# A change to a kernel

A Trainium2 kernel in raw Bass. Each change is traced through the code before it is run; then its result is given, and at the end why.

## The inputs

From the reference program:

~~~python
D_MODEL = 1024
BATCH = 1
SEQ = 512
DEPTH = 1
HEAD_DIM = 64
SB_HEADS = 8
SA_HEADS = 8
SA_KV_HEADS = 2
IDX_HEADS = 8
IDX_DIM = 32
TOPK_MAX = 256
Q_BLOCK = 128
D_FF = 4 * D_MODEL
EPS = 1e-6
SB_W = SB_HEADS * HEAD_DIM
SA_QW = SA_HEADS * HEAD_DIM
SA_KVW = SA_KV_HEADS * HEAD_DIM
IDX_QW = IDX_HEADS * IDX_DIM
SPLIT_SIZES = (SB_W, SB_W, SB_W, SA_QW, SA_KVW, SA_KVW, IDX_QW, IDX_DIM, IDX_HEADS, D_MODEL, D_MODEL)
PROJ_W = SB_W * 3 + SA_QW + 2 * SA_KVW + IDX_QW + IDX_DIM + IDX_HEADS + 2 * D_MODEL
kernel_name = "hybrid_stickbreak_dsa_gated_block"
_drawn_inputs = setup_inputs
def setup_inputs(seed: int = 0) -> dict:
    key = jax.random.key(seed)
    ks = jax.random.split(key, 16)
    L = DEPTH
    def nrm(k, shape, fan_in):
        return jax.random.normal(k, shape, jnp.float32) * (fan_in ** -0.5)
    def gain(k, shape):
        return 1.0 + 0.02 * jax.random.normal(k, shape, jnp.float32)
    return {
        "x": jax.random.normal(ks[0], (BATCH, SEQ, D_MODEL), jnp.float32),
        "norm_mix": gain(ks[1], (L, D_MODEL)),
        "w_in": nrm(ks[2], (L, D_MODEL, PROJ_W), D_MODEL),
        "q_norm_sb": gain(ks[3], (L, HEAD_DIM)),
        "k_norm_sb": gain(ks[4], (L, HEAD_DIM)),
        "q_norm_sa": gain(ks[5], (L, HEAD_DIM)),
        "k_norm_sa": gain(ks[6], (L, HEAD_DIM)),
        "w_branch_sb": nrm(ks[7], (L, SB_W, D_MODEL), SB_W),
        "w_branch_sa": nrm(ks[8], (L, SA_QW, D_MODEL), SA_QW),
        "w_out": nrm(ks[9], (L, D_MODEL, D_MODEL), D_MODEL),
        "norm_mlp": gain(ks[10], (L, D_MODEL)),
        "w_ff1": nrm(ks[11], (L, D_MODEL, D_FF), D_MODEL),
        "w_ff2": nrm(ks[12], (L, D_FF, D_MODEL), D_FF),
    }
def setup_inputs(seed=0):
    import zlib
    import numpy as np
    out = dict(_drawn_inputs(seed))
    spreads = {}
    factors = {'q_norm_sb': 8.0, 'k_norm_sb': 8.0, 'q_norm_sa': 8.0, 'k_norm_sa': 8.0, 'norm_mlp': 3.367}
    for name, (base, spread) in spreads.items():
        noise = np.random.default_rng([zlib.crc32(name.encode()), seed]).standard_normal(out[name].shape)
        drawn = base * np.exp(spread * noise) if base else spread * noise
        out[name] = __import__('jax').numpy.asarray(drawn.astype(out[name].dtype))
    for name, factor in factors.items():
        out[name] = (out[name] * factor).astype(out[name].dtype)
    return out
~~~

## The kernel

This version passes the check below. Parts that the changes do not touch are left out, as marked.

~~~python
from contextlib import ExitStack
import concourse.bass as bass
from concourse import mybir
ALU = mybir.AluOpType
ACT = mybir.ActivationFunctionType
AX = mybir.AxisListType
F32 = mybir.dt.float32
F32R = mybir.dt.float32r
I32 = mybir.dt.int32
BF16 = mybir.dt.bfloat16
P = 128
S = 512
D = 1024
FF = 4 * D
TB = S // P
KD = D // P
HD = 64
SBH = 8
SAH, SAKV = 8, 2
GQ = SAH // SAKV
IXH, IXD = 8, 32
TOPK = min(256, S // 4)
EPS = 1e-6
MASKED = -1e30
TAKEN = -3e38
C_QSB, C_KSB, C_VSB, C_QSA, C_KVI = 0, 512, 1024, 1536, 2048
C_KW = 2560
C_GATE = 2600
RAW, CUT, SLAB = 4, 2, 2048
GROUPS = [C_KVI, C_QSB, C_KSB, C_QSA, C_VSB]
KVI, QSB, KSB, QSA, VSB = range(5)
SL_PROJ = 0
SL_GATE = SL_PROJ + 2 * len(GROUPS)
SL_BR = SL_GATE + 8
SL_OUT = SL_BR + 4
SL_FF = SL_OUT + 4
FG = 8
A11, S2, A12, S1, S4, S3, A22 = range(7)
HI = [A11, A12, S1, S2, S3, S4, A22]
LAST_BANK = [0, 1, 4, 5, 6, 7, 2, 3, 0]
OUT_PARTS = [(u % TB, 512 * (u // TB), 512 * (u // TB) + 512) for u in range(7)] + [(3, 512, 768), (3, 768, 1024)]
ZCOL = [0, 512, 1024, 896]
ZW = 1280
WARM = (4, 3)
def block_kernel(nc, x, norm_mix, w_in, q_norm_sb, k_norm_sb, q_norm_sa, k_norm_sa,
                 w_branch_sb, w_branch_sa, w_out, norm_mlp, w_ff1, w_ff2, out):
    ctx = ExitStack()
    with ctx:
        def sb(name, shape, dt, where=ctx):
            return where.enter_context(nc.sbuf_tensor(name, shape, dt))
        def sem(name):
            return ctx.enter_context(nc.semaphore(name))
        early = ExitStack()
        kv_sb = sb("kv_sb", [P, 2, 4, S], F32, early)
        kT_sb, v_sb = kv_sb[:, 0], kv_sb[:, 1]
        k_sa = sb("k_sa", [P, S], F32, early)
        v_sa = sb("v_sa", [P, TB, P], F32, early)
        lg = sb("lg", [P, 2, ZW], F32, early)
# ... lines 59 to 88 left out
        oT_sb = qo_sb[:, 0::2, :]
        qT_sa = sb("qT_sa", [P, 4, S], F32)
        ident = sb("ident", [P, P], F32)
        const_f = sb("const_f", [P, 3, P], F32)
# ... lines 93 to 114 left out
        def slot(j, n=1):
            return gates[:, j:j + n, :].rearrange("p a b -> p (a b)")
        x_tok = gates[:, 0:8, :].rearrange("p (m a) b -> p m (a b)", m=TB)
        xres = x_tok
        SQ = 8
# ... lines 120 to 128 left out
        b11, b12, b21, b22 = (r.rearrange("p (j n c) -> p n j c", j=2, n=2)[:, n] for r in raw_w for n in (0, 1))
        def pair(t):
            return t.rearrange("p (j c) -> p j c", j=2)
        t1, t2 = (pair(qT_sa[:, 2 * j:2 * j + 2, :].rearrange("p a b -> p (a b)")) for j in (0, 1))
        t3, t4 = pair(slot(10, 2)), t2
        right = {A11: b11, S2: t2, A12: b21, S1: t1, S4: b22, S3: t3, A22: t4}
        zsum = [slot(8), slot(9)]
        home3 = [(pair(cut3_hi[:, a:a + 1024]), pair(cut3_lo[:, a:a + 1024])) for a in (0, 1024)] + [
            (pair(home_hi[:, :]), pair(home_lo[:, :]))]
        home4 = [(pair(cut_hi[:, s, a:a + 1024]), pair(cut_lo[:, s, a:a + 1024])) for s in range(2) for a in (0, 1024)]
        home = [home3[j] for j in (1, 2, 0, 1, 2, 0, 2)]
        last_right = [b11, b21, b12, b22]
# ... lines 141 to 156 left out
        MOFF = [0, 128, 384, 768]
        topmask = [topm[:, MOFF[b]:MOFF[b] + (b + 1) * P] for b in range(TB)]
        weights = [gates[:, a:a + 3, :].rearrange("p a b -> p (a b)")[:, 0:ZW] for a in (8, 11)]
        sa_s = [lg_flat[:, j * S:(j + 1) * S] for j in range(4)]
        sa_bias = [qo_sb[:, 2 * j + 1, :] for j in range(4)]
        pT = [kv_sb[:, j].rearrange("p a b -> p (a b)").rearrange("p (g i r t) -> p g i r t", g=SAKV, i=4, r=2)
              for j in range(2)]
        ps = ctx.enter_context(nc.psum_tensor("ps", [P, 8 * S], F32))
        def bank(j, a=0, b=S):
            return ps[:, j * S + a:j * S + b]
# ... lines 167 to 222 left out
        tri_done = sem("tri_done")
# ... lines 224 to 231 left out
        bias_done = sem("bias_done")
        s_done = sem("s_done")
        smax_done = sem("smax_done")
        p_done = sem("p_done")
        pn_done = sem("pn_done")
# ... lines 237 to 270 left out
        def rows(w, r0, nk, c0, nc_):
            return w[r0:r0 + nk * P, c0:c0 + nc_].rearrange("(k p) c -> p k c", p=P)
        x_d = x[0]
        win, wsb, wsa, wout, wf1, wf2 = w_in[0], w_branch_sb[0], w_branch_sa[0], w_out[0], w_ff1[0], w_ff2[0]
        def slab_source(i):
            if i < SL_GATE:
                g, half = divmod(i - SL_PROJ, 2)
                return [(0, P, 4, rows(win, half * 512, 4, GROUPS[g], 512))]
            if i < SL_BR:
                return [(0, P, 8, rows(win, 0, 8, C_GATE + 256 * (i - SL_GATE), 256))]
            if i < SL_OUT:
# ... lines 282 to 285 left out
                return [(64 * g, 64, 4, wsa[256 * g:256 * g + 256, c0:c0 + 512].rearrange("(r d) c -> d r c", d=HD))
                        for g in range(SAKV)]
            n, half = divmod(i - SL_OUT, 2)
            return [(0, P, 4, rows(wout, half * 512, 4, n * 512, 512))]
        def slab_arrived(i):
            n = sum(len(slab_source(j)) for j in range(i % RAW, i + 1, RAW))
            return raw_in[i % RAW], 16 * n
        def slab_used(i):
            if i < SL_GATE:
                g, half = divmod(i - SL_PROJ, 2)
                return (proj_done, 4 * g + 4) if half or g == 0 else (half_done, g)
            if i < SL_BR:
                return gate_done, 2 * (i - SL_GATE) + 2
            if i < SL_OUT:
                return br_done, 4 * (i - SL_BR) + 4
            n, half = divmod(i - SL_OUT, 2)
            return (wo_done, 4 * n + 4) if half or n == 1 else (half_done, len(GROUPS))
        def ff_arrived(j, g):
            return raw_in[(SL_FF + j) % RAW], 16 * g + slab_arrived(SL_FF - RAW + j)[1] + 16
        def ff_slab(n, half):
            if isinstance(n, int) and n == 0 and half == 0:
                return cut3_hi[:, :], cut3_lo[:, :]
            return cut_hi[:, half, :], cut_lo[:, half, :]
        def prod_end(g, q):
            return 14 * g + 2 * q + 2
        def cut_slot(i, part, k, nk):
            w = SLAB // nk
            return part[:, i % CUT, k * w:(k + 1) * w]
        def act_cut(i, part=0, parts=1):
            if part == 0:
                nc.scalar.wait_ge(*slab_arrived(i))
                if i >= CUT:
                    nc.scalar.wait_ge(*slab_used(i - CUT))
            w = SLAB // parts
            cut = nc.scalar.activation(cut_slot(i, cut_hi, part, parts), raw[:, i % RAW, part * w:(part + 1) * w], ACT.Copy)
            if part == parts - 1:
                cut.then_inc(hi_done, 1)
        def dve_cut(i, part=0, parts=1):
            nc.vector.wait_ge(hi_done, i + 1)
            w = SLAB // parts
            cut = nc.vector.tensor_tensor(cut_slot(i, cut_lo, part, parts), raw[:, i % RAW, part * w:(part + 1) * w],
                                          cut_slot(i, cut_hi, part, parts).bitcast(F32), ALU.subtract)
            if part == parts - 1:
                cut.then_inc(lo_done, 1)
        def stationary_weights(i, k, nk, col, dst, rhs_hi, rhs_lo, start, stop):
            w_hi = cut_slot(i, cut_hi, k, nk)[:, col:col + P]
            w_lo = cut_slot(i, cut_lo, k, nk)[:, col:col + P]
            nc.tensor.matmul(dst, w_hi, rhs_hi, start=start, stop=False)
            nc.tensor.matmul(dst, w_hi, rhs_lo, start=False, stop=False)
            return nc.tensor.matmul(dst, w_lo, rhs_hi, start=False, stop=stop)
        def moving_weights(i, k, dst, l_hi, l_lo, start, stop):
            w_hi, w_lo = cut_slot(i, cut_hi, k, 4), cut_slot(i, cut_lo, k, 4)
            nc.tensor.matmul(dst, l_hi, w_hi, start=start, stop=False)
            nc.tensor.matmul(dst, l_hi, w_lo, start=False, stop=False)
            return nc.tensor.matmul(dst, l_lo, w_hi, start=False, stop=stop)
        def proj_bank(g, m):
            return (0, 1, 6, 7)[m] if g == VSB else m
        def gate_bank(f):
            return 6 if f == 0 or f >= 8 and f % 2 else 7
        def sa_head(n):
            r, g = divmod(n % 8, SAKV)
            return GQ * g + r
        block = ctx.enter_context(nc.Block())
        @block.sync
        def _(sp):
            def load(i):
                if i >= RAW:
                    sp.wait_ge(lo_done, i - RAW + 1)
                if i == RAW + 1:
                    sp.wait_ge(half_cut, 2)
                for p0, np_, nk, src in slab_source(i):
                    dst = raw[p0:p0 + np_, i % RAW, :].rearrange("p (k c) -> p k c", k=nk)
                    sp.dma_start(dst, src).then_inc(raw_in[i % RAW], 16)
            sp.dma_start(x_tok[:, 0, :], x_d[0:P, :]).then_inc(x_in[0], 16)
            def load_half(i, hf):
                dst = raw[:, i, :].rearrange("p (k c) -> p k c", k=4)
                sp.dma_start(dst[:, 2 * hf:2 * hf + 2, :], rows(win, 512 * i + 256 * hf, 2, GROUPS[KVI], 512)
                             ).then_inc(raw_in[i] if hf else half_in[i], 16)
            load_half(0, 0)
            sp.dma_start(x_tok[:, 1, :], x_d[P:2 * P, :]).then_inc(x_in[1], 16)
            load_half(0, 1)
            load_half(1, 0)
            load_half(1, 1)
            for m in range(2, TB):
                sp.dma_start(x_tok[:, m, :], x_d[m * P:(m + 1) * P, :]).then_inc(x_in[m], 16)
            for j, g in enumerate((q_norm_sb, k_norm_sb, q_norm_sa, k_norm_sa)):
                sp.dma_start(gain_rows[j:j + 1, :].rearrange("o (a b) -> o a b", b=HD),
                             g.unsqueeze(1).to_broadcast([1, 2, HD])).then_inc(gains_in, 16)
            sp.dma_start(kw_raw, rows(win, 0, 8, C_KW, 40)).then_inc(kw_in, 16)
            for i in range(2, 6):
                load(i)
            sp.wait_ge(kix_out, 1)
            for quad in range(4):
                p = slice(IXD * quad, IXD * quad + IXD)
                sp.dma_start(k_in[p, :], k_parts[quad % 2][0:IXD, :].bitcast(F32)).then_inc(ix_stacked, 16)
            sp.wait_ge(tr_out, 4)
            for quad in range(4):
                p = slice(IXD * quad, IXD * quad + IXD)
                for h in range(4):
                    sp.dma_start(q_in[p, h::4, :],
# ... lines 386 to 393 left out
            def load_f(n, half):
                j = (SL_FF + half) % RAW
                sp.dma_start(raw[:, j, :].rearrange("p (k c) -> p k c", k=8),
                             wf1[:, bass.ds(512 * n + 256 * half, 256)].rearrange("(k p) c -> p k c", p=P)
                             ).then_inc(raw_in[j], 16)
            def load_w(n, half):
                j = (SL_FF + 2 + half) % RAW
                sp.dma_start(raw[:, j, :].rearrange("p (j c) -> p j c", j=2),
                             wf2[bass.ds(512 * n, 512), :].rearrange("(j h p) c -> h p j c", h=2, p=P)[half]
                             ).then_inc(raw_in[j], 16)
# ... lines 404 to 413 left out
            def load_round(g, f0=True, rest=True):
                if f0:
                    sp.wait_ge(f_lo, 2 * g + 3)
                    load_f(g + 2, 0)
                if rest:
                    sp.wait_ge(r_lo, 7 * g + 1)
                    load_w(g + 1, 0)
                    if f0:
                        sp.wait_ge(f_lo, 2 * g + 4)
                        load_f(g + 2, 1)
                    sp.wait_ge(r_lo, 7 * g + 5)
                    load_w(g + 1, 1)
# ... lines 426 to 434 left out
        def _(pool):
            count = [0]
            def link(ins):
                count[0] += 1
                ins.then_inc(pool_self, 1)
                pool.wait_ge(pool_self, count[0])
            pool.memset(minus_half[:, :], -0.5)
            pool.memset(one_row, 1.0).then_inc(one_row_made, 1)
# ... lines 443 to 452 left out
            def rows_rsqrt(m):
                pool.wait_ge(row_sq, m + 1)
                link(pool.tensor_scalar(row_ms[:, m:m + 1], row_ss[:, m:m + 1], 1.0 / D, EPS, ALU.mult, ALU.add))
                pool.tensor_tensor(row_r[:, m:m + 1], row_ms[:, m:m + 1], minus_half[:, 0:1],
                                   ALU.pow).then_inc(row_ready, 1)
# ... lines 458 to 488 left out
            for n in range(32):
                b, w = n // 8, (n // 8 + 1) * P
                bias = sa_bias[n % 4][:, 0:w]
                if n == 4:
                    for i in range(SL_GATE + 2, SL_GATE + 5):
# ... lines 494 to 497 left out
                if n >= 4:
                    pool.wait_ge(smax_done, n - 3)
                if n % 8 == 0:
                    if b:
# ... lines 502 to 504 left out
                else:
                    pool.wait_ge(bias_done, n)
                    pool.tensor_scalar(bias, sa_bias[(n - 1) % 4][:, 0:w], 2.0 ** (sa_head(n - 1) - sa_head(n)), None,
                                       ALU.mult).then_inc(bias_done, 1)
            for f in range(8):
# ... lines 510 to 513 left out
            def left_low(g, q):
                pool.wait_ge(l_hi, 7 * g + HI.index(q) + 1)
                return pool.tensor_tensor(left_lo[:, q], left[q], left_hi[:, q].bitcast(F32), ALU.subtract).then_inc(l_lo, 1)
# ... lines 517 to 534 left out
            for c in range(4):
                pool.wait_ge(hid_hi, c + 1)
                pool.tensor_tensor(left_lo[:, c], pair(hid[:, c, :]), left_hi[:, c].bitcast(F32), ALU.subtract).then_inc(hid_lo, 1)
        @block.scalar
        def _(act):
            A = nc.scalar.activation
            def norm_square(m, src, junk):
                A(junk, src, ACT.Square, accum_out=row_ss[:, m:m + 1]).then_inc(row_sq, 1)
            def norm_hi(u, dst):
                m, hf = divmod(u % 8, 2)
                act.wait_ge(nt_done, u + 1)
                A(dst[:, 4 * hf:4 * hf + 4, m * P:(m + 1) * P],
                  bank(4 + u % 2).rearrange("p (a b) -> p a b", a=4), ACT.Copy).then_inc(nt_hi, 1)
            def act_half(i):
                act.wait_ge(half_in[i], 16)
                A(cut_slot(i, cut_hi, 0, 2), raw[:, i, 0:SLAB // 2], ACT.Copy).then_inc(half_hi, 1)
            act.dma_start(mix_row, norm_mix).then_inc(mix_row_in, 16)
            nc.scalar.preload_act_table_set("natural_log_exp_and_others")
            for m in range(TB):
# ... lines 554 to 557 left out
                if m == 0:
                    act_half(0)
                elif m == 1:
                    norm_hi(0, a_hi)
                    act.wait_ge(raw_in[0], 16)
# ... lines 563 to 579 left out
            def square(n):
                g, m = divmod(n, TB)
                act.wait_ge(proj_done, n + 1)
                if n >= 1:
                    act.wait_ge(ss_done, n)
                w = P if g == KVI else S
                A(slot(2)[:, 0:w], bank(m, 0, w), ACT.Square).then_inc(sq_done, 1)
            def turned(n):
                g, m = divmod(n, TB)
                act.wait_ge(tr_done, n + 1)
                b, t = 4 + n % 2, slice(m * P, (m + 1) * P)
                if g == KVI:
                    A(k_sa[:, t], bank(b, 0, P), ACT.Copy, scale=gain[:, 3:4])
                    A(q_parts[0][:, :, t], bank(b, P, 3 * P).rearrange("p (a b) -> p a b", a=2),
                      ACT.Copy).then_inc(qix_hi, 1)
                else:
                    dst, gj = {QSB: (q_sb, 0), KSB: (kT_sb, 1), QSA: (qT_sa, 2)}[g]
                    A(dst[:, :, t], bank(b).rearrange("p (a b) -> p a b", a=4), ACT.Copy,
                      scale=gain[:, gj:gj + 1]).then_inc(tr_out, 1)
            def index_start():
                act.wait_ge(wT_done, 1)
                A(w_tok[:, :, :], bank(7, 0, TB * IXH).rearrange("p (a b) -> p a b", a=TB), ACT.Copy,
                  scale=IXH ** -0.5).then_inc(w_ready, 1)
                act.wait_ge(ix_stacked, 20 * 16)
                A(q_stack[:, 0:4, :], q_in[:, 0:4, :], ACT.Copy).then_inc(ix_ready, 1)
            def index_relus(part, cut=None):
                for u in range(4 * part, 4 * part + 4):
                    w = (u // 8 + 2) * P
                    act.wait_ge(rel_done, u + 1)
                    if u >= 2:
                        act.wait_ge(score_done, u - 1)
                    A(rel[u % 2][:, 0:w], bank(6 + u % 2, 0, w), ACT.Relu, scale=IXD ** -0.5).then_inc(relu_done, 1)
                    if cut is not None:
                        act_cut(cut, u % 4, 4)
# ... lines 614 to 638 left out
            def zset(h):
                return ps[:, 3 * (h % 2) * S:3 * (h % 2) * S + ZW]
            def decay(h):
                act.wait_ge(z_done, h + 1)
                if h >= 2:
                    act.wait_ge(tri_done, h - 1)
                buf = lg[:, h % 2, :]
                A(buf, zset(h), ACT.Abs).then_inc(act_self, 1)
                act.wait_ge(act_self, 2 * h + 1)
                A(buf, buf, ACT.Exp, scale=-1.0).then_inc(act_self, 1)
            def log_of_decay(h):
                buf = lg[:, h % 2, :]
                act.wait_ge(act_self, 2 * h + 2)
                A(buf, buf, ACT.Ln, bias=1.0).then_inc(ln_done, 1)
            def gate_out(f):
                act.wait_ge(gate_done, f + 1)
                A(gates[:, f, :], bank(gate_bank(f)), ACT.Exp, scale=-1.0).then_inc(gate_exp, 1)
            glns = [0]
            def gate_sigmoid(f):
                act.wait_ge(gate_exp, f + 1)
                A(gates[:, f, :], gates[:, f, :], ACT.Ln, bias=1.0).then_inc(gate_ln, 1)
                glns[0] += 1
                act.wait_ge(gate_ln, glns[0])
                A(gates[:, f, :], gates[:, f, :], ACT.Exp, scale=-1.0).then_inc(gsb_ready if f < 8 else gsa_ready, 1)
# ... lines 663 to 680 left out
            for n in range(32 + 2):
                if n < 32:
                    w, j = (n // 8 + 1) * P, n % 4
                    act.wait_ge(smax_done, n + 1)
                    A(sa_s[j][:, 0:w], sa_s[j][:, 0:w], ACT.Exp, bias=snmax[:, j:j + 1], scale=-1.0,
                      accum_out=sum_p[:, j:j + 1]).then_inc(p_done, 1)
                if n >= 2:
# ... lines 688 to 707 left out
            for c in range(8):
                if c == 4:
                    act.wait_ge(osa_out, 8)
                A(b_hi[:, c, :], (oT_sb if c < 4 else qT_sa)[:, c % 4, :], ACT.Copy).then_inc(o_hi, 1)
            gate_out(15)
            gate_sigmoid(15)
# ... lines 714 to 724 left out
            def f_high(n, half):
                act.wait_ge(*ff_arrived(half, n))
                A(ff_slab(n, half)[0], raw_f[half], ACT.Copy).then_inc(f_hi, 1)
# ... lines 728 to 740 left out
            def ff1_bank(c, first):
                return bank(2) if first and c == 2 else bank(6 + c % 2)
            def relu(n, c, first=False):
                act.wait_ge(f1_done, 4 * n + c + 1)
                if not first:
                    act.wait_ge(s_made, 4 * (n - 1) + (3 if c % 2 == 0 else 4))
                    act.wait_ge(l_lo, 7 * (n - 1) + (1 if c % 2 == 0 else 7))
                A(hid[:, c, :], ff1_bank(c, first), ACT.Relu).then_inc(f1_relu, 1)
            def left_high(n, q, first=False):
                if q in (A11, A12, A22):
                    act.wait_ge(f1_sq, 4 * n + 4)
                else:
                    act.wait_ge(s_made, 4 * n + q_made[q])
                if not first:
                    act.wait_ge(prod_done, prod_end(n - 1, q))
                A(left_hi[:, q], left[q], ACT.Copy).then_inc(l_hi, 1)
# ... lines 757 to 759 left out
            def right_high(g, q, first=False):
                if q in (A11, A12, S4):
                    act.wait_ge(*ff_arrived(2 if q == A11 else 3, g))
                else:
                    act.wait_ge(t_made, 4 * g + t_turn[q])
                if first and q in (A11, A12):
                    act.wait_ge(f1_done, 2)
                elif not (first and q == S2):
                    back, user = home_of[q]
                    act.wait_ge(prod_done, prod_end(g + back, user))
                A(home[q][0], right[q], ACT.Copy).then_inc(r_hi, 1)
            def hidden_high(c):
                act.wait_ge(f1_sq, 4 * (FG - 1) + c + 1)
                act.wait_ge(prod_done, prod_end(FG - 2, c))
                A(left_hi[:, c], pair(hid[:, c, :]), ACT.Copy).then_inc(hid_hi, 1)
            def last_high(u):
                act.wait_ge(*ff_arrived(2 + u % 2, FG - 1))
                if u < 2:
                    act.wait_ge(f1_done, 4 * (FG - 1) + 2)
                else:
                    act.wait_ge(prod_done, prod_end(FG - 2, (S1, S3)[u - 2]))
                A(home_last[u][0], last_right[u], ACT.Copy).then_inc(last_hi, 1)
# ... lines 782 to 803 left out
            def act_round_end(g):
                act.wait_ge(f1_done, 4 * (g + 1) + 2)
                f_high(g + 2, 0)
                right_high(g, S3)
                relu(g + 1, 2)
                right_high(g, A22)
                right_high(g + 1, A11)
                relu(g + 1, 3)
                left_high(g + 1, A11)
            def act_last_end(g):
                last_high(0)
                hidden_high(1)
                right_high(g, S3)
                relu(g + 1, 2)
                last_high(1)
                last_high(2)
                hidden_high(2)
                right_high(g, A22)
                last_high(3)
                relu(g + 1, 3)
                hidden_high(3)
# ... lines 825 to 832 left out
        def _(dve):
            count = [0]
            def link(ins):
                count[0] += 1
                ins.then_inc(dve_self, 1)
                dve.wait_ge(dve_self, count[0])
            V = nc.vector
            dve.wait_ge(ident_done, 1)
# ... lines 841 to 848 left out
            def norm_scale(m, dst, src, g):
                dve.wait_ge(row_ready, m + 1)
                V.scalar_tensor_tensor(out=dst, in0=src, scalar=row_r[:, m:m + 1], in1=g,
                                       op0=ALU.mult, op1=ALU.mult).then_inc(row_scaled, 1)
            def norm_lo(u, hi, lo):
                m, hf = divmod(u % 8, 2)
                at = (slice(None), slice(4 * hf, 4 * hf + 4), slice(m * P, (m + 1) * P))
                dve.wait_ge(nt_hi, u + 1)
                V.tensor_tensor(lo[at], bank(4 + u % 2).rearrange("p (a b) -> p a b", a=4), hi[at].bitcast(F32),
                                ALU.subtract).then_inc(nt_cut, 1)
            def dve_half(i):
                dve.wait_ge(half_hi, i + 1)
                V.tensor_tensor(cut_slot(i, cut_lo, 0, 2), raw[:, i, 0:SLAB // 2], cut_slot(i, cut_hi, 0, 2).bitcast(F32),
                                ALU.subtract).then_inc(half_cut, 1)
# ... lines 863 to 879 left out
            def topk_steps():
                for b in range(1, TB):
                    dve.wait_ge(causal_done, b)
                    for r in range(TOPK // 8):
                        link(V.max(best8[:, :], topmask[b]))
                        link(V.match_replace(out=topmask[b], in_to_replace=best8[:, :], in_values=topmask[b],
                                             imm_value=TAKEN))
                        yield
                    V.tensor_scalar(topmask[b], topmask[b], TAKEN * 0.5, MASKED, ALU.is_gt, ALU.mult).then_inc(mask_ready, 1)
                    yield
            steps = topk_steps()
            def topk(n):
                for _ in range(n):
                    next(steps, None)
            def head_sums(n):
                g, m = divmod(n, TB)
                nh = 2 if g == KVI else 8
                dve.wait_ge(sq_done, n + 1)
                if n >= 2:
                    dve.wait_ge(hr_done, n - 1)
                V.tensor_reduce(head_ss[:, n % 2, 0:nh], slot(2)[:, 0:nh * HD].rearrange("p (h d) -> p h d", d=HD),
                                AX.X, ALU.add).then_inc(ss_done, 1)
            def head_scaled(n):
                g, m = divmod(n, TB)
                nh = 2 if g == KVI else 8
                if n >= 2:
# ... lines 906 to 933 left out
            for g in range(5):
# ... lines 935 to 940 left out
                if g == QSB:
                    for m in range(TB):
                        dve.wait_ge(qix_hi, m + 1)
                        t = slice(m * P, (m + 1) * P)
                        V.tensor_tensor(q_parts[1][:, :, t], bank(4 + m % 2, P, 3 * P).rearrange("p (a b) -> p a b", a=2),
                                        q_parts[0][:, :, t].bitcast(F32), ALU.subtract).then_inc(tr_out, 1)
# ... lines 947 to 974 left out
                            V.tensor_copy(q_stack[:, 4:8, :], q_in[:, 4:8, :]).then_inc(ix_ready, 1)
                        if g >= KSB:
                            topk(1)
                        head_scaled(4 * g + m)
                else:
                    for m in range(TB):
                        dve.wait_ge(proj_done, 16 + m + 1)
                        V.tensor_copy(v_sb[:, m, :], bank(proj_bank(VSB, m))).then_inc(proj_out, 1)
                        topk((1, 1, 5, 0)[m])
                if g in (KSB, QSA):
                    dve_cut(2 * g + 3)
                if g in (KSB, QSA):
                    topk(4)
            def zset(h):
                return ps[:, 3 * (h % 2) * S:3 * (h % 2) * S + ZW]
            def softplus(h):
                buf = lg[:, h % 2, :]
                dve.wait_ge(ln_done, h + 1)
                link(V.scalar_tensor_tensor(out=buf, in0=zset(h), scalar=0.0, in1=buf, op0=ALU.max, op1=ALU.add))
                for j in (2, 1):
                    here, after = buf[:, ZCOL[j] + P:ZCOL[j] + (4 - j) * P], buf[:, ZCOL[j + 1]:ZCOL[j + 1] + (3 - j) * P]
                    link(V.tensor_tensor(here, here, after, ALU.add))
            def softplus_cut(h):
                buf = lg[:, h % 2, :]
                if h >= 1:
                    dve.wait_ge(tri_done, h)
                link(V.tensor_copy(sp_hi[:, :], buf))
                V.tensor_tensor(sp_lo[:, :], buf, sp_hi[:, :].bitcast(F32), ALU.subtract).then_inc(sp_done, 1)
            def sa_values_out(u):
                b, rp = divmod(u, 2)
                dve.wait_ge(pv_done, u + 1)
                V.tensor_copy(qT_sa[:, 2 * rp:2 * rp + 2, b * P:(b + 1) * P],
                              bank(4 + u % 2, 0, 2 * P).rearrange("p (a b) -> p a b", a=2)).then_inc(osa_out, 1)
            def sa_logits(n):
                w, j = (n // 8 + 1) * P, n % 4
                dve.wait_ge(s_done, n + 1)
                dve.wait_ge(bias_done, n + 1)
                dve.wait_ge(tri_done, 7 if n < 2 else 8)
                if n >= 4:
                    dve.wait_ge(pt_done, n - 3)
                V.tensor_tensor_reduce(out=sa_s[j][:, 0:w], in0=bank(n % 2, 0, w), in1=sa_bias[j][:, 0:w],
                                       scale=-1.0, scalar=3.0e38, op0=ALU.add, op1=ALU.min,
                                       accum_out=snmax[:, j:j + 1]).then_inc(smax_done, 1)
            def pair_out(c):
                dve.wait_ge(av_done, c + 1)
                V.tensor_copy(oT_sb[:, c, :], bank(6)).then_inc(osb_out, 1)
            for c in range(SBH // 2):
                softplus(2 * c)
                softplus_cut(2 * c)
                softplus(2 * c + 1)
                topk(1 if c == 0 else 0)
                softplus_cut(2 * c + 1)
                if c == 0:
                    dve_cut(SL_GATE + 1)
                if c:
                    pair_out(c - 1)
                if c == 3:
                    sa_logits(0)
                    sa_logits(1)
                topk((8, 8, 6, 0)[c])
            for n in range(2, 32 + 2):
                if n == 4:
                    pair_out(3)
                q = n - 2
                w, j = (q // 8 + 1) * P, q % 4
                dve.wait_ge(p_done, q + 1)
                link(V.reciprocal(rcp_l[:, j:j + 1], sum_p[:, j:j + 1]))
                V.tensor_scalar(sa_s[j][:, 0:w], sa_s[j][:, 0:w], rcp_l[:, j:j + 1], None, ALU.mult).then_inc(pn_done, 1)
                if n < 32:
                    sa_logits(n)
                topk(0 if n < 8 else 1 if n < 20 else 60)
                if n % 8 in (5, 6) and n < 32:
                    if n == 5:
                        dve.wait_ge(lo_done, SL_GATE + 5)
                    dve_cut(SL_GATE + 5 + n // 8, n % 8 - 5, 2)
                if n >= 8 and n % 4 == 0:
                    sa_values_out(n // 4 - 2)
            sa_values_out(7)
            for c in range(8):
                dve.wait_ge(o_hi, c + 1)
                V.tensor_tensor(b_lo[:, c, :], (oT_sb if c < 4 else qT_sa)[:, c % 4, :],
                                b_hi[:, c, :].bitcast(F32), ALU.subtract).then_inc(o_cut, 1)
            dve_cut(SL_BR + 1)
# ... lines 1058 to 1070 left out
            def add_to_x(n, m):
                part = xres[:, m, n * 512:(n + 1) * 512]
                return V.tensor_tensor(part, bank(m), part, ALU.add)
# ... lines 1074 to 1079 left out
            def f_low(n, half):
                dve.wait_ge(f_hi, 2 * n + half + 1)
                hi, lo = ff_slab(n, half)
                V.tensor_tensor(lo, raw_f[half], hi.bitcast(F32), ALU.subtract).then_inc(f_lo, 1)
            f_low(0, 0)
            def second_sum(m):
                dve.wait_ge(wo_done, 4 + m + 1)
                add_to_x(1, m).then_inc(wo_out, 1)
            def second_scale(m):
                norm_scale(TB + m, xn2[m % 2], xres[:, m, :], mlp_gain)
            def second_lo(m):
                norm_lo(2 * (TB + m), b_hi, b_lo)
                norm_lo(2 * (TB + m) + 1, b_hi, b_lo)
# ... lines 1093 to 1106 left out
            def ff1_bank(c, first):
                return bank(2) if first and c == 2 else bank(6 + c % 2)
            def square(n, c, first=False):
                dve.wait_ge(f1_relu, 4 * n + c + 1)
                V.scalar_tensor_tensor(out=hid[:, c, :], in0=ff1_bank(c, first), scalar=0.0, in1=hid[:, c, :],
                                       op0=ALU.max, op1=ALU.mult).then_inc(f1_sq, 1)
            def right_low(g, q):
                dve.wait_ge(r_hi, 7 * g + q + 1)
                hi, lo = home[q]
                V.tensor_tensor(lo, right[q], hi.bitcast(F32), ALU.subtract).then_inc(r_lo, 1)
            def t1_t3(g, first=False):
                if not first:
                    dve.wait_ge(r_lo, 7 * (g - 1) + 6)
                    dve.wait_ge(t_made, 4 * (g - 1) + 4)
                dve.wait_ge(*ff_arrived(2, g))
                V.tensor_tensor(t1, b12, b11, ALU.subtract).then_inc(t_made, 1)
                dve.wait_ge(*ff_arrived(3, g))
                V.tensor_tensor(t3, b22, b12, ALU.subtract).then_inc(t_made, 1)
            def t2_made(g, first=False):
                if not first:
                    dve.wait_ge(r_lo, 7 * (g - 1) + 7)
                dve.wait_ge(t_made, 4 * g + 1)
                V.tensor_tensor(t2, b22, t1, ALU.subtract).then_inc(t_made, 1)
            def t4_made(g):
                dve.wait_ge(t_made, 4 * g + 3)
                dve.wait_ge(r_lo, 7 * g + 2)
                V.tensor_tensor(t4, b21, t2, ALU.subtract).then_inc(t_made, 1)
            BANK = {A11: 0, A12: 0, S2: 2, S3: 2, A22: 2, S1: 4, S4: 4}
            PART = {A12: (0, 0), S1: (2, 1), S4: (0, 1), S3: (2, 1), A22: (2, 0)}
            WROTE = {A11: (-1, S2), S2: (0, A11), A12: (-1, A12), S1: (-1, S3), S4: (-1, S4), S3: (0, S1), A22: (-1, A22)}
            def drain(g, q, first=False, last=False):
                back, wrote = WROTE[q]
                for t in range(2):
                    dve.wait_ge(prod_done, prod_end(g, q) - 1 + t)
                    if last and q == A22:
                        dve.wait_ge(z_added, 4 + t + 1)
                    elif not (first and back):
                        dve.wait_ge(drained, 14 * (g + back) + 2 * wrote + t + 1)
                    src = bank(BANK[q] + t)
# ... lines 1146 to 1155 left out
            def add_z(m, n, drains):
                for t in range(2):
                    dve.wait_ge(drained, drains + t + 1)
                    part = xres[:, m + t, n * 512:(n + 1) * 512]
                    V.tensor_tensor(part, part, zsum[t], ALU.add).then_inc(z_added, 1)
# ... lines 1161 to 1182 left out
            def dve_round_end(g, first=False):
                f_low(g + 2, 0)
                t1_t3(g + 1)
                square(g + 1, 2)
                drain(g, S4, first)
                right_low(g, A22)
                drain(g, S3, first)
                t2_made(g + 1)
                right_low(g + 1, A11)
                square(g + 1, 3)
                drain(g, A22, first)
            def last_low(u):
                dve.wait_ge(last_hi, u + 1)
                hi, lo = home_last[u]
                V.tensor_tensor(lo, last_right[u], hi.bitcast(F32), ALU.subtract).then_inc(last_lo, 1)
# ... lines 1198 to 1227 left out
        def _(pe):
            T = nc.tensor
            def norm_turn(m, src):
                pe.wait_ge(row_scaled, m + 1)
                for hf in range(2):
                    u = 2 * m + hf
                    if u >= 2:
                        pe.wait_ge(nt_cut, u - 1)
                    for k in range(4):
                        t = T.transpose(bank(4 + u % 2, k * P, (k + 1) * P),
                                        src[:, (4 * hf + k) * P:(4 * hf + k + 1) * P], ident[:, :])
                    t.then_inc(nt_done, 1)
            def keep_warm(n):
                for _ in range(n):
                    T.matmul(bank(3), ident_b, cold_b[:, :], start=True, stop=True)
# ... lines 1243 to 1250 left out
            def slab_ready(i):
                pe.wait_ge(lo_done, i + 1)
            def project_part(g, half, m, between=None, first=False):
                for k in range(4):
                    kk, t = 4 * half + k, slice(m * P, (m + 1) * P)
                    if first and k == 0:
                        if half:
# ... lines 1258 to 1267 left out
            def project(g, half, index=False):
                slab_ready(SL_PROJ + 2 * g + half)
                for m in range(3 if g == VSB and half else TB):
# ... lines 1271 to 1279 left out
                    if half == 1:
                        mm.then_inc(proj_done, 1)
                    elif m == TB - 1:
                        mm.then_inc(half_done, 1)
                    if half == 0:
                        turn(4 * (g - 1) + m)
            def turn(n):
                g, m = divmod(n, TB)
                pe.wait_ge(proj_out, n + 1)
                if n >= 2:
                    pe.wait_ge(tr_out, n - 1)
                for k in range(3 if g == KVI else 4):
                    t = T.transpose(bank(4 + n % 2, k * P, (k + 1) * P), tok[n % 2][:, k * P:(k + 1) * P], ident[:, :])
                t.then_inc(tr_done, 1)
# ... lines 1294 to 1315 left out
            def index_weights():
                pe.wait_ge(kix_out, 1)
                for m in range(TB):
                    t = T.transpose(bank(7, m * IXH, (m + 1) * IXH), kw_sb[32:40, m * P:(m + 1) * P], ident[32:40, 32:40])
                t.then_inc(wT_done, 1)
            def index_logits(u):
                b, h = u // 8 + 1, u % 8
                if u >= 2:
                    pe.wait_ge(relu_done, u - 1)
                T.matmul(bank(6 + u % 2, 0, (b + 1) * P), q_stack[:, h, b * P:(b + 1) * P],
                         k_stack[:, 0:(b + 1) * P], start=True, stop=True).then_inc(rel_done, 1)
# ... lines 1327 to 1331 left out
            def zt(h, i, t0=None):
                t0 = i if t0 is None else t0
                a = 3 * (h % 2) * S + ZCOL[i]
                return ps[:, a + (t0 - i) * P:a + (4 - i) * P]
            def logits(c):
                if c:
                    pe.wait_ge(a_done, 2 * c)
                for i in range(4):
                    for h in (2 * c, 2 * c + 1):
                        p = slice(64 * (h % 2), 64 * (h % 2) + 64)
                        T.matmul(zt(h, i), kT_sb[p, c, i * P:(i + 1) * P], q_sb[p, c, i * P:S],
                                 start=(i != 3), stop=False, skip_group_check=True)
                for h in (2 * c, 2 * c + 1):
                    for i in range(4):
                        mm = T.matmul(zt(h, i)[:, 0:P], ident_b, mask_b, start=False, stop=False, skip_group_check=True)
                    mm.then_inc(z_done, 1)
            def sum_later(h):
                pe.wait_ge(sp_done, h + 1)
                for i in range(4):
                    for j in range(i, min(i + 2, 4)):
                        a, last = ZCOL[j], j == min(i + 1, 3)
                        if j == 3:
                            mm = T.matmul(zt(h, i, j), tri_f if i == j else below_f, lg[:, h % 2, a:a + P],
                                          start=False, stop=True, skip_group_check=True)
                            continue
                        with_r = tri_r if i == j else ones_r if i == 0 else below_r
                        T.matmul(zt(h, i, j), with_r, sp_hi[:, a:a + (4 - j) * P],
                                 start=False, stop=False, skip_group_check=True)
                        T.matmul(zt(h, i, j), with_r, sp_lo[:, a:a + (4 - j) * P],
                                 start=False, stop=last, skip_group_check=True)
                mm.then_inc(tri_done, 1)
            def weighted_values(c):
                pe.wait_ge(a_done, 2 * c + 2)
                if c == 0:
                    pe.wait_ge(gate_exp, 1)
                else:
                    pe.wait_ge(osb_out, c)
                for i in range(4):
                    for h in (2 * c, 2 * c + 1):
                        p0 = 64 * (h % 2)
                        mm = T.matmul(bank(6, i * P, S)[p0:p0 + 64, :], v_sb[:, i, h * HD:(h + 1) * HD],
                                      weights[h % 2][:, ZCOL[i]:ZCOL[i] + (4 - i) * P], start=(i == 0), stop=(i == 3),
                                      skip_group_check=True)
                mm.then_inc(av_done, 1)
            def gate(f, k0=0, k1=KD):
                i = SL_GATE + f // 2
                if k0 == 0:
                    slab_ready(i)
                    if f < 2:
                        pe.wait_ge(proj_out, 19 + f)
                    elif f < 9:
                        pe.wait_ge(gate_exp, f)
                    elif f == 9:
                        pe.wait_ge(osb_out, 4)
                    else:
                        pe.wait_ge(gate_exp, f - 1)
                for k in range(k0, k1):
                    mm = stationary_weights(i, k, KD, (f % 2) * P, bank(gate_bank(f)), a_hi[:, k, :], a_lo[:, k, :],
                                            start=(k == 0), stop=(k == KD - 1))
                if k1 == KD:
                    mm.then_inc(gate_done, 1)
            def sa_scores(pair):
                b, r = divmod(pair, GQ)
                if pair:
                    pe.wait_ge(smax_done, 2 * pair)
                for g in range(SAKV):
                    p = slice(64 * g, 64 * g + 64)
                    T.matmul(bank(g, 0, (b + 1) * P), qT_sa[p, r, b * P:(b + 1) * P],
                             k_sa[p, 0:(b + 1) * P], start=True, stop=True).then_inc(s_done, 1)
            pe.wait_ge(const_cut, 1)
            pe.wait_ge(tr_out, 16)
            pe.wait_ge(proj_out, 18)
            pe.wait_ge(score_done, 24)
            for c in range(SBH // 2):
                logits(c)
                if c == 0:
                    project_part(VSB, 1, 3).then_inc(proj_done, 1)
                gate(2 * c)
                if c:
                    weighted_values(c - 1)
                gate(2 * c + 1, 0, 2)
                sum_later(2 * c)
                gate(2 * c + 1, 2, 6)
                sum_later(2 * c + 1)
                if c == 3:
                    pe.wait_ge(a_done, 7)
                    sa_scores(0)
                gate(2 * c + 1, 6, 8)
            weighted_values(3)
            sa_scores(1)
            def sa_turn(n):
                b = n // 8
                pe.wait_ge(pn_done, n + 1)
                if n >= 2:
                    pe.wait_ge(pt_out, n - 1)
                for i in range(b + 1):
                    t = T.transpose(bank(2 + n % 2, i * P, (i + 1) * P), sa_s[n % 4][:, i * P:(i + 1) * P], ident[:, :])
                t.then_inc(pt_done, 1)
            def sa_values(u):
                b = u // 2
                pe.wait_ge(pt_out, 4 * u + 4)
                if u >= 2:
                    pe.wait_ge(osa_out, u - 1)
                for i in range(b + 1):
                    for g in range(SAKV):
                        mm = T.matmul(bank(4 + u % 2, 0, 2 * P)[64 * g:64 * g + 64, :], v_sa[:, i, 64 * g:64 * g + 64],
                                      pT[u % 2][:, g, i], start=(i == 0), stop=(i == b))
                mm.then_inc(pv_done, 1)
            pe.wait_ge(a_done, 8)
            for pair in range(16):
                sa_turn(2 * pair)
                if pair < 14:
                    gate(8 + pair // 2, 4 * (pair % 2), 4 * (pair % 2) + 2)
                else:
                    gate(15, *((0, 2), (2, 3))[pair - 14])
                sa_turn(2 * pair + 1)
                if pair < 14:
                    sa_scores(pair + 2)
                    gate(8 + pair // 2, 4 * (pair % 2) + 2, 4 * (pair % 2) + 4)
                if pair and pair % 2 == 0:
                    sa_values(pair // 2 - 1)
            gate(15, 3, 5)
            sa_values(7)
            gate(15, 5, 8)
            pe.wait_ge(osa_out, 8)
            for q in range(4):
                i = SL_BR + q
                slab_ready(i)
                for j in range(4):
                    if q == 1 and j == 2:
                        pe.wait_ge(gate_exp, 16)
                    if q >= 2:
                        pe.wait_ge(br_out, 4 * (q - 2) + j + 1)
                    for k in range(4):
                        c = 4 * (q % 2) + k
                        if q < 2 and j == 0:
                            pe.wait_ge(o_cut, c + 1)
                        mm = stationary_weights(i, k, 4, j * P, bank(4 * (q % 2) + j), b_hi[:, c, :], b_lo[:, c, :],
                                                start=(k == 0), stop=(k == 3))
                    mm.then_inc(br_done, 1)
            def out_part(n, half, m):
                for k in range(4):
                    kk, t = 4 * half + k, slice(m * P, (m + 1) * P)
                    if n == 0 and m == 0:
                        pe.wait_ge(mg_cut, kk + 1)
                    mm = moving_weights(SL_OUT + 2 * n + half, k, bank(m), a_hi[:, kk, t], a_lo[:, kk, t],
                                        start=(kk == 0), stop=(kk == 7))
                return mm
            slab_ready(SL_OUT)
            pe.wait_ge(br_out, 12)
            for m in range(TB):
                mm = out_part(0, 0, m)
            mm.then_inc(half_done, 1)
# ... lines 1485 to 1498 left out
            def ff1_part(n, c, a, b, into=None):
                w_hi, w_lo = ff_slab(n, c // 2)
                dst = bank(6 + c % 2 if into is None else into, a, b)
                for k in range(KD):
                    w = slice(256 * k + (c % 2) * P, 256 * k + (c % 2) * P + P)
                    T.matmul(dst, w_hi[:, w], b_hi[:, k, a:b], start=(k == 0), stop=False)
                    T.matmul(dst, w_hi[:, w], b_lo[:, k, a:b], start=False, stop=False)
                    mm = T.matmul(dst, w_lo[:, w], b_hi[:, k, a:b], start=False, stop=(k == KD - 1))
                return mm
            def ff1(n, c, a=0):
                if c % 2 == 0:
                    pe.wait_ge(f_lo, 2 * n + c // 2 + 1)
                pe.wait_ge(f1_sq, 4 * n + c - 1)
                ff1_part(n, c, a, S).then_inc(f1_done, 1)
            BANK = {A11: 0, A12: 0, S2: 2, S3: 2, A22: 2, S1: 4, S4: 4}
            BEFORE = {A11: (-1, A12), S2: (-1, A22), S1: (-1, S4), A12: (0, A11), S4: (0, S1), S3: (0, S2), A22: (0, S3)}
# ... lines 1515 to 1544 left out
            def pe_round(g, first=False):
                ff1(g + 1, 0)
                product(g, A11, first)
                product(g, S2, first)
                ff1(g + 1, 1)
                product(g, A12, first)
                product(g, S1, first)
                ff1(g + 1, 2)
                product(g, S4, first)
                product(g, S3, first)
                ff1(g + 1, 3)
                product(g, A22, first)
# ... lines 1557 to 1560 left out
            for v, (m, c0, c1) in enumerate(OUT_PARTS):
# ... lines 1562 to 1564 left out
                if u in (4, 5):
                    pe.wait_ge(f1_sq, 4 * (FG - 1) + u - 1)
                elif u == 8:
                    pe.wait_ge(x_final, 1)
                else:
# ... lines 1570 to 1581 left out
_INS = ["x", "norm_mix", "w_in", "q_norm_sb", "k_norm_sb", "q_norm_sa", "k_norm_sa",
        "w_branch_sb", "w_branch_sa", "w_out", "norm_mlp", "w_ff1", "w_ff2"]
_OUTS = [((1, S, D), "float32")]
def kernel(**inputs):
# ... lines 1586 to 1591 left out
    for name in _INS:
        a = _np.ascontiguousarray(inputs[name])
        arrays[f"in_{name}_dram"] = a
        args.append(nc.dram_tensor(f"in_{name}_dram", a.shape, _mybir.dt.from_np(a.dtype), kind="ExternalInput").ap())
    for i, (shape, dtype) in enumerate(_OUTS):
        dt = _mybir.dt.from_np(_np.dtype(dtype))
        args.append(nc.dram_tensor(f"out_{i}_dram", shape, dt, kind="ExternalOutput").ap())
# ... lines 1599 to 1603 left out
~~~

## The check

Each version is built for the chip and then run in the instruction-level simulator with its race detector on. The run must end, and the outputs must be finite and agree with the reference within bounds. A version can fail by a data race, a semaphore race, a deadlock, NaN or inf, wrong values, a read of memory that it has not written, or a refusal by the build. The simulator fills memory that was never written with NaN and refuses most reads of bytes that still belong to an earlier tile. The race detector takes semaphore waits and drains, with what follows from them, as order. Queue order serves between TensorE's matmuls and transposes, except in the row-tile case below; on another engine it does not order a compute instruction's write after an earlier compute instruction's read, whatever the distance. It also counts as data races, when nothing orders them, two engines on one PSUM bank and 32-partition quadrant, reads included; two matmuls from different row tiles of one tiling mode into one bank and quadrant; and two Pool instructions in which different Q7 cores both read or both write the same 16 partitions, the cores being counted from each operand's start partition. A wait on an engine's compute instruction covers its earlier compute instructions. Most reads of SBUF or PSUM bytes last written under another tensor's name are refused, padding included.

## Change 1, to the kernel above

~~~diff
--- before.py
+++ after.py
@@ -342,6 +342,10 @@
             return (0, 1, 6, 7)[m] if g == VSB else m
         def gate_bank(f):
             return 6 if f == 0 or f >= 8 and f % 2 else 7
+        def score_bank(n):
+            b, r = divmod(n // 2, GQ)
+            a = (r * P, r % 2 * 2 * P, 0, 0)[b]
+            return bank(n % 2, a, a + (b + 1) * P)
         def sa_head(n):
             r, g = divmod(n % 8, SAKV)
             return GQ * g + r
@@ -1007,12 +1011,12 @@
                               bank(4 + u % 2, 0, 2 * P).rearrange("p (a b) -> p a b", a=2)).then_inc(osa_out, 1)
             def sa_logits(n):
                 w, j = (n // 8 + 1) * P, n % 4
-                dve.wait_ge(s_done, n + 1)
+                dve.wait_ge(s_done, 8 if n < 8 else n // 4 * 4 + 4 if n < 16 else n + 1)
                 dve.wait_ge(bias_done, n + 1)
                 dve.wait_ge(tri_done, 7 if n < 2 else 8)
                 if n >= 4:
                     dve.wait_ge(pt_done, n - 3)
-                V.tensor_tensor_reduce(out=sa_s[j][:, 0:w], in0=bank(n % 2, 0, w), in1=sa_bias[j][:, 0:w],
+                V.tensor_tensor_reduce(out=sa_s[j][:, 0:w], in0=score_bank(n), in1=sa_bias[j][:, 0:w],
                                        scale=-1.0, scalar=3.0e38, op0=ALU.add, op1=ALU.min,
                                        accum_out=snmax[:, j:j + 1]).then_inc(smax_done, 1)
             def pair_out(c):
@@ -1390,14 +1394,15 @@
                                             start=(k == 0), stop=(k == KD - 1))
                 if k1 == KD:
                     mm.then_inc(gate_done, 1)
-            def sa_scores(pair):
-                b, r = divmod(pair, GQ)
-                if pair:
-                    pe.wait_ge(smax_done, 2 * pair)
-                for g in range(SAKV):
-                    p = slice(64 * g, 64 * g + 64)
-                    T.matmul(bank(g, 0, (b + 1) * P), qT_sa[p, r, b * P:(b + 1) * P],
-                             k_sa[p, 0:(b + 1) * P], start=True, stop=True).then_inc(s_done, 1)
+            def sa_scores(first, count=1):
+                if first:
+                    pe.wait_ge(smax_done, 2 * first)
+                for pair in range(first, first + count):
+                    b, r = divmod(pair, GQ)
+                    for g in range(SAKV):
+                        p = slice(64 * g, 64 * g + 64)
+                        T.matmul(score_bank(2 * pair + g), qT_sa[p, r, b * P:(b + 1) * P],
+                                 k_sa[p, 0:(b + 1) * P], start=True, stop=True).then_inc(s_done, 1)
             pe.wait_ge(const_cut, 1)
             pe.wait_ge(tr_out, 16)
             pe.wait_ge(proj_out, 18)
@@ -1415,10 +1420,9 @@
                 sum_later(2 * c + 1)
                 if c == 3:
                     pe.wait_ge(a_done, 7)
-                    sa_scores(0)
+                    sa_scores(0, 4)
                 gate(2 * c + 1, 6, 8)
             weighted_values(3)
-            sa_scores(1)
             def sa_turn(n):
                 b = n // 8
                 pe.wait_ge(pn_done, n + 1)
@@ -1446,7 +1450,10 @@
                     gate(15, *((0, 2), (2, 3))[pair - 14])
                 sa_turn(2 * pair + 1)
                 if pair < 14:
-                    sa_scores(pair + 2)
+                    if pair in (2, 4):
+                        sa_scores(pair + 2, 2)
+                    elif pair >= 6:
+                        sa_scores(pair + 2)
                     gate(8 + pair // 2, 4 * (pair % 2) + 2, 4 * (pair % 2) + 4)
                 if pair and pair % 2 == 0:
                     sa_values(pair // 2 - 1)
~~~

### Trace

1. Hunks in order.
 - `score_bank(n)` is new: columns `a` to `a + (b+1)*P` of bank `n % 2`.
 - `sa_logits`: the `s_done` threshold changes, and `in0` becomes `score_bank(n)` (PSUM banks 0 and 1).
 - `sa_scores(first, count)`: one `smax_done` wait per call, except with `first` = 0, which has none; then `count` pairs of matmuls into `score_bank`.
 - In the `c == 3` trip, `sa_scores(0, 4)` replaces `sa_scores(0)`; `sa_scores(1)` after `weighted_values(3)` is gone.
 - In the pair loop, pairs 2 and 4 issue two score pairs each, pairs 6 to 13 issue one, and pairs 0, 1, 3 and 5 issue none.

2. Indices. With `b, r = divmod(n // 2, GQ)`:
 - n = 0..7 gives b = 0 and a = 0, 128, 256, 384 with width 128, ending at 512.
 - n = 8..15 gives b = 1 and a = 0, 256, 0, 256 with width 256, ending at 512.
 - n = 16..31 gives a = 0 with width 384 or 512.

 The `w` in `sa_logits` is `(n // 8 + 1) * P`, the same width. PE passes `2 * pair + g`, so `n // 2` is the pair and `n % 2` is g. Every output stays in one bank, as the Trainium skill's PSUM page requires, and DVE still has one PSUM input.

3. Is every pair issued once, in order? The calls are (0,4), then pair 2: (4,2), pair 4: (6,2), and pairs 6..13: 8..15. That is 16 pairs and 32 `s_done` increments, with increment n+1 belonging to score n.

4. Does DVE wait enough? For n < 8 it waits for 8, which is all of batch 0. For n = 8..11, `n // 4 * 4 + 4` is 12, pairs 4 and 5. For n = 12..15 it is 16, pairs 6 and 7. From n = 16 it is n + 1, as before. No reader starts before its batch has finished, so PE is not writing bank 0 or 1 under a DVE read in the batched part. For n = 16, PE may be writing bank 1 while DVE reads bank 0, which are different banks.

5. Does PE wait enough before overwriting? `sa_scores(4, 2)` waits for `smax_done` 8, so scores 0..7 have been read. `sa_scores(6, 2)` waits for 12, covering 8..11, whose columns it reuses. `sa_scores(8)` waits for 16, and each later one for `2 * first`. No write meets an unread score or a bank in use.

6. Several matmuls with `start=True` now land in one bank before it is read. Does a later one destroy an earlier score? The skill's PSUM page states that `first_mm` clears bits, not data, over the bank. Each of these groups is one matmul with `stop=True` and disjoint columns, so nothing accumulates afterwards and the values stay.

7. Row tiles. g = 0 uses partitions 0:64 and writes bank 0 only; g = 1 uses 64:128 and writes bank 1 only. Within one bank all score matmuls come from one row tile, so different row tiles never share a bank in a batch. The earlier writes there, `logits(3)` and `sum_later(6)`, are separated by `pe.wait_ge(a_done, 7)`, an increment that follows head 6's finished sums.

8. The first batch covers all of banks 0 and 1, where pair 0 alone took columns 0..127. Who else holds them? `zset(6)` is columns 0..1279, banks 0 to 2. DVE's softplus reads of it precede `sp_done`, which `sum_later` waits for; the last reader is the weight step that `a_done` 7 reports (its lines are left out, but the count is the one guarding the old matmuls in that bank). `zset(7)` is banks 3 to 5, gates use 7 and weighted values 6. The operands are ready too: `qT_sa` and `k_sa` are covered by `pe.wait_ge(tr_out, 16)`.

9. `s_done` 3 used to follow `weighted_values(3)`, hence `a_done` 8. Does `sa_logits(2)` lose an order it needs? It writes `sa_s[2]`, `lg_flat` 1024..1151, which is inside head 6's half. It still waits for `tri_done` 8. In addition `dve.wait_ge(p_done, 1)` comes first at n = 2, and that exponential follows Act's earlier instructions in its program; a wait on an engine's compute instruction covers its earlier compute instructions. `sa_logits(3)`, which writes head 7's half, comes later still. This closes.

10. Removed PE waits: `smax_done` 2, 4, 6, 10 and 14. Did a neighbour rest on them? `sa_turn` has its own `pn_done` and `pt_out` waits, `sa_values` has `pt_out` and `osa_out`, and `gate` has `slab_ready`, `gate_exp` and `osb_out`. `pe.wait_ge(a_done, 8)` still stands before `sa_turn(0)` writes bank 2. None needs the removed ones.

11. Can the larger thresholds deadlock?
 - `sa_logits(0)` waits for `s_done` 8. PE issues those eight matmuls after `sum_later(7)` and `a_done` 7, the same place that gave increments 1 and 2, with no wait between them.
 - `sa_logits(8)` at DVE trip 8 needs 12. PE reaches `sa_scores(4, 2)` after `sa_turn(5)`, needing `pn_done` 6 (trip 7) and `smax_done` 8 (end of trip 7), both earlier.
 - `sa_logits(12)` needs 16. `sa_scores(6, 2)` follows `sa_turn(9)`, needing `pn_done` 10 (trip 11) and `smax_done` 12 (trip 11).
 - `sa_logits(16)` needs `sa_turn(13)`, `pn_done` 14 (trip 15) and `smax_done` 16 (trip 15).

 The old calls for pairs 4, 6 and 8 waited for the same 8, 12 and 16 at the same positions, so PE gains no wait.

12. `qT_sa` is overwritten by `sa_values_out(u)` in block `u // 2`. For u = 0 the wait is `pv_done` 1, from `sa_values(0)` in pair 2, long after pairs 0..3 read block 0. For u = 2 it is `pv_done` 3, in pair 6, after pairs 4..7 were scored. Scores are issued no later than before, so this closes.

13. Weighing: no fault was found. The riskiest new access is the first batch filling banks 0 and 1 before any read, closed by `a_done` 7 in front and `s_done` 8 behind, with `smax_done` 8 guarding the reuse. The left-out lines are Act's and Pool's, which the diff leaves alone. The forecast is a pass.

Verdict before the run: it passes the check (chance of passing: 93 in 100).

### Result

The version passed the check. It also gave the right result on a Trainium2 chip.

## Why change 1 passed

A near version failed with a data race:

~~~text
PsumBankConflict: PSUM bank conflict (core 0): DVE READ(ps) and the earlier PE WRITE(ps) both use PSUM bank 0, partitions 0-31, and nothing orders them: the earlier instruction is PE instruction #1003 and engine DVE is only synchronized with PE instructions through #997.
Prior Instruction I-4109 :  PE Matmult out=[dt.float32@ps_set+384:[[4096, 128], [1, 128]]] in=[dt.float32@k_sa_set:[[512, 64], [1, 128]], dt.float32@qT_sa_set+1536:[[2048, 64], [1, 128]]] start_tensor_calc=True stop_tensor_calc=True tile_size=(64, 128) tile_position=(0, 0)  update:S[s_done]++1
[cut]
~~~

From that version to this one:

~~~diff
--- before.py
+++ after.py
@@ -1012,5 +1012,5 @@
             def sa_logits(n):
                 w, j = (n // 8 + 1) * P, n % 4
-                dve.wait_ge(s_done, n + 1)
+                dve.wait_ge(s_done, 8 if n < 8 else n // 4 * 4 + 4 if n < 16 else n + 1)
                 dve.wait_ge(bias_done, n + 1)
                 dve.wait_ge(tri_done, 7 if n < 2 else 8)
~~~

The batch could most easily have broken at its own first read. `sa_scores(0, 4)` issues eight matmuls with no wait between them, and the even scores 0, 2, 4 and 6 all write bank 0, at columns 0, 128, 256 and 384. A DVE read of score 0 that starts after the first matmul meets the later ones in the same bank. Disjoint columns do not help: the Trainium skill's PSUM page says two engines on one bank and quadrant collide whatever the address.

In the near version the wait is `dve.wait_ge(s_done, n + 1)`. Its message names a matmul writing `ps_set+384`, which is pair 3, g = 0, the seventh of the batch. DVE is covered only through #997, six below #1003. That fits `sa_logits(0)` waiting for `s_done` 1, so this is the likely reader; the message does not name its n.

The passing line waits for 8 when n < 8, then for 12 and 16 in the two batches of pairs. Every write of a batch is then complete before any read. In the other direction, `pe.wait_ge(smax_done, 2 * first)` holds the next batch until all earlier scores are read: 8 before pair 4, 12 before pair 6. In the older kernel, one score per bank at a time and `smax_done` before each next pair gave the same protection.

The trace in hindsight. Step 4 decided it, with step 5 for the other direction: the thresholds 8, 12 and 16 cover whole batches, and the near version's race shows what happens without them. Step 13 has a false sentence: "The left-out lines are Act's and Pool's". Left-out lines also lie in PE and DVE code, such as `product`, `project` and `drain`; the deciding score lines are printed. The other counts hold on recount: 16 pairs, 32 increments, dropped waits 2, 4, 6, 10 and 14. Step 8 rested on unprinted `a_done` lines for the last reader of `zset(6)`, and step 9 on Act's order in partly unprinted code. The pass shows no race reported at either place, and the chip gave the right result.

To carry over. When several matmuls are batched into one PSUM bank at different columns, check that the first reader on another engine waits for the last matmul of the batch in that bank, since the collision rule goes by bank and quadrant rather than by address.
